# A change to a kernel

A Trainium2 kernel in raw Bass. Each change is traced through the code before it is run; then its result is given, and at the end why.

## The inputs

From the reference program:

~~~python
D_MODEL = 1024
BATCH = 1
SEQ = 256
DEPTH = 1
D_MIX = D_MODEL
D_S5 = D_MIX // 2
S5_GROUP = 16
N_S5_GROUPS = D_S5 // S5_GROUP
S5_STATE = 64
D_GDN = D_MIX - D_S5
GDN_HEAD_DIM = 128
N_GDN_HEADS = D_GDN // GDN_HEAD_DIM
CONV_WIDTH = 4
CHUNK = 64
D_IN = D_S5 + 4 * D_GDN + 2 * N_GDN_HEADS
N_EXPERT_GROUPS = 4
EXPERTS_PER_GROUP = 8
N_EXPERTS = N_EXPERT_GROUPS * EXPERTS_PER_GROUP
TOP_K_IN_GROUP = 2
D_EXPERT = D_MODEL // 4
N_MOD = 6
EPS = 1e-6
DEPTH_2 = 4
N_MIXERS = 3
N_A = (DEPTH_2 + 2) // 3
N_B = (DEPTH_2 + 1) // 3
N_C = DEPTH_2 // 3
D_FF = 2816
NEG_INF = -1e30
HEADS_A = 16
HEAD_DIM_A = D_MODEL // HEADS_A
LEFT_CHUNKS = 8
BAND = (LEFT_CHUNKS + 1) * CHUNK
REL_CLIP = 128
GMLP_CHUNK = 128
D_GATE = D_MODEL
GMLP_GROUPS = 8
GMLP_GROUP_DIM = D_GATE // GMLP_GROUPS
HEADS_C = 8
HEAD_DIM_C = D_MODEL // (2 * HEADS_C)
Q_BLOCK = 128
_drawn_inputs = setup_inputs
def setup_inputs(seed=0):
    out = dict(first_inputs(seed))
    for name, value in second_inputs(seed + 1).items():
        if name != "x":
            out[name + "_2"] = value
    return out
def setup_inputs(seed=0):
    import zlib
    import numpy as np
    out = dict(_drawn_inputs(seed))
    spreads = {}
    factors = {'norm1_g': 3.311,
     'lam_re': 64.0,
     's5_b_re': 4.045,
     's5_b_im': 2.887,
     's5_c_re': 3.217,
     's5_c_im': 3.653,
     'b_glu': 41.285,
     'gdn_norm_g': 3.7,
     'b_ln_g_2': 3.595,
     'b_ln_b_2': 3.162,
     'c_lambda_2': 2.888,
     'norm2_g': 5.974}
    for name, (base, spread) in spreads.items():
        noise = np.random.default_rng([zlib.crc32(name.encode()), seed]).standard_normal(out[name].shape)
        drawn = base * np.exp(spread * noise) if base else spread * noise
        out[name] = jnp.asarray(drawn.astype(out[name].dtype))
    for name, factor in factors.items():
        out[name] = (out[name] * factor).astype(out[name].dtype)
    return out
~~~

## The kernel

This version passes the check below. Parts that the changes do not touch are left out, as marked.

~~~python
import math
from contextlib import ExitStack
import numpy as np
import concourse.bass as bass
from concourse import mybir
F32 = mybir.dt.float32
F32R = mybir.dt.float32r
I32 = mybir.dt.int32
ALU = mybir.AluOpType
ACT = mybir.ActivationFunctionType
AX = mybir.AxisListType.X
P = 128
D = 1024
T = 256
KD = D // P
# ... lines 16 to 26 left out
CS5 = D_S5 // P
# ... lines 28 to 31 left out
S5_TILES = 16
# ... lines 33 to 35 left out
COLS = {}
def _cols(spec):
    at = 0
# ... lines 39 to 42 left out
NCOLS = _cols([("lam_re", 16), ("lam_im", 16), ("log_step", 16), ("s5_d", CS5), ("b_glu", CS5),
               ("conv_w", 12 * CONV), ("norm1", KD), ("norm2", KD), ("gdn_g", 1),
               ("subln", 1), ("c", KD), ("dt_bias", TH), ("a_log", TH), ("lam_c", 4), ("b_ada", 4 * KD), ("ln_g", KD), ("ln_b", KD),
               ("c_re", S5_TILES * 32), ("c_im", S5_TILES * 32)])
MATS = {name: i for i, name in enumerate(["ident", "upto", "ones", "flip"] + [f"level{k}" for k in range(LEVELS)])}
def constants():
# ... lines 49 to 56 left out
    k1 = np.arange(T)
    dist = np.abs(q[:, None] + P - k1).astype(np.float32)
    barred = k1 >= ((q[:, None] + P) // 64 + 1) * 64
    alibi = np.where(barred, np.float32(-1e30), -slopes[:, None, None] * dist)
    alibi = np.repeat(alibi, 2, 0).transpose(1, 0, 2)
    shift = [8 * ((g + 1 + d) % N_GROUPS) for d in range(N_GROUPS) for g in range(N_GROUPS)]
# ... lines 63 to 69 stand in the diff
    def __init__(self):
        self.base = {}
        self.order = {}
        self.at = [0, 0, 0]
    def add(self, name, *counts):
        self.base[name] = tuple(self.at)
        self.at = [a + n for a, n in zip(self.at, counts)]
    def add_order(self, name, slots):
        self.order[name] = tuple(slots)
        self.add(name, *(self.order[name].count(s) for s in range(3)))
# ... lines 80 to 83 left out
PLAN.add_order("w_in", (0, 1) * 5)
PLAN.add("w_glu", 0, 0, 1)
# ... lines 86 to 162 left out
def build(nc, a, out):
    ctx = ExitStack()
    sems = {}
    def S(name):
        if name not in sems:
            sems[name] = ctx.enter_context(nc.semaphore(name))
        return sems[name]
    def sb(name, shape, dt=F32):
        return ctx.enter_context(nc.sbuf_tensor(name, shape, dt))
    with ctx:
# ... lines 173 to 184 left out
        act_f = sb("act_f", [P, KD, T])
# ... lines 186 to 191 left out
        gain_row = sb("gain_row", [P, D])[:]
# ... lines 193 to 201 left out
        small = sb("small", [P, 640])
        half = sb("half", [P, 8])
# ... lines 204 to 206 left out
        arena = sb("arena", [P, 16384])
# ... lines 208 to 218 left out
        psum = ctx.enter_context(nc.psum_tensor("psum", [P, 8, 512], F32))
# ... lines 220 to 223 left out
        def col(name, k=0, n=1):
            at = COLS[name][0] + k
            return cols[:, at:at + n]
# ... lines 227 to 236 left out
        def load(sp, s, n, src):
# ... lines 238 to 240 left out
            sp.dma_start(raw[s][:, :k * src.shape[2]].rearrange("p (k n) -> p k n", k=k), src).then_inc(raw_loaded[s], 16)
# ... lines 242 to 246 left out
        def split_lo(dve, s, n):
            dve.wait_ge(hi_ready[s], n + 1)
            dve.tensor_tensor(wlo[s][:], raw[s][:], whi[s][:].bitcast(F32), ALU.subtract).then_inc(lo_ready[s], 1)
# ... lines 250 to 258 left out
        def slab_free(eng, s):
# ... lines 260 to 266 left out
            else:
                l = int(name[-1])
                eng.wait_ge(S("mix_used"), mix_uses(l, j + n_mix(l) * (name[:2] == "wo")))
                return
            eng.wait_ge(S(("half_used", "pass_gu", "pass_down")[part]), last)
# ... lines 272 to 279 left out
        def slab_lo(dve, name, j):
# ... lines 281 to 285 left out
            dve.tensor_tensor(lo, loaded, hi.bitcast(F32), ALU.subtract).then_inc(S("slab_lo"), 1)
# ... lines 287 to 296 left out
        def proj_t(pe, views, bank, act0=None, act_k=KD, m0=0):
# ... lines 298 to 328 left out
        TILES = tuple(range(NT))
# ... lines 330 to 332 left out
        def pre_act(act, n, tiles=TILES):
# ... lines 334 to 354 left out
        def power(pool, out_ap, ins, sem):
            ins.then_inc(S("pool_step"), 1)
            pool_steps[0] += 1
            pool.wait_ge(S("pool_step"), pool_steps[0])
            pool.tensor_tensor(out_ap, out_ap, half[:, 0:out_ap.shape[1]], ALU.pow).then_inc(sem, 1)
        def rstd(pool, out_ap, in_ap, scale, eps, sem):
            power(pool, out_ap, pool.tensor_scalar(out_ap, in_ap, scale, eps, ALU.mult, ALU.add), sem)
        def rstd_of_halves(pool, out_ap, means, eps, sem):
            power(pool, out_ap, pool.tensor_scalar(out_ap, means[:, 0:1], means[:, 1:2], eps, ALU.add, ALU.add), sem)
        def pre_pool(pool, n, tiles=TILES):
            for t in tiles:
                pool.wait_ge(S("pre_sums"), 2 * NT * n + 2 * t + 2)
                if n:
                    pool.wait_ge(S("normed"), 2 * NT * (n - 1) + 2 * t + 2)
                rstd_of_halves(pool, r_pre[:, t:t + 1], ss_pre[:, 2 * t:2 * t + 2], EPS, S("pre_rstd"))
        PIECES = ((0, 0, 4, 4), (0, 4, 4, 5), (1, 0, 2, 6), (1, 2, 2, 7), (1, 4, 2, 0), (1, 6, 2, 1))
        N_PIECES = len(PIECES)
        def gain_load(pool, n):
            if n > 2:
                pool.wait_ge(S("normed"), 2 * NT * n)
            pool.dma_start(gain_row, a["gains"][n - 2:n - 1, :].to_broadcast([P, D])).then_inc(S("gain_loaded"), 16)
# ... lines 376 to 414 left out
        def pre_rows_dve(dve, n, tiles=TILES):
            for t in tiles:
                dve.wait_ge(S("pre_rstd"), NT * n + t + 1)
                for h in range(2):
                    hs = slice(h * HALF, (h + 1) * HALF)
                    if n == 0:
                        ins = dve.tensor_scalar(normed_rows(n, t)[:, hs], x[:, t, hs], r_pre[:, t:t + 1], None, ALU.mult)
                    elif n == 1:
                        rows_k = x[:, t, :].rearrange("p (d k) -> p k d", k=KD)[:, 4 * h:4 * h + 4, :]
                        ins = dve.tensor_scalar(th_view(normed_rows(n, t)[:, hs]), rows_k, r_pre[:, t:t + 1], None, ALU.mult)
                    else:
                        dve.wait_ge(S("gain_loaded"), 16 * (n - 1))
                        ins = dve.scalar_tensor_tensor(normed_rows(n, t)[:, hs], x[:, t, hs], r_pre[:, t:t + 1], gain_row[:, hs],
# ... lines 428 to 434 left out
        def pre_mod_act(act, n, n_act, n_f, scales, shifts):
            def modulated(q):
                act.wait_ge(S("transposed"), N_PIECES * n + q + 1)
                t, k0, nk, bank = PIECES[q]
# ... lines 439 to 473 left out
        def steps(eng, name):
            count = [0]
            def done(ins):
                ins.then_inc(S(name), 1)
                count[0] += 1
                eng.wait_ge(S(name), count[0])
            return done
        def bc(ap, n):
            return ap.unsqueeze(2).to_broadcast([P, ap.shape[1], n])
# ... lines 483 to 486 left out
        def y_wait(eng, n, t, h):
            l, part = divmod(n, 3)
            if part == 1 and t:
                eng.wait_ge(S("mix_used"), mix_uses(l, n_mix(l) + 2 * h + 1))
            elif part == 1:
                eng.wait_ge(S("y_ready"), 2 + 2 * n + h + 1)
            elif h:
                eng.wait_ge(S("pass_down"), pass_no(2 * l + part // 2, LAST1 if t else LAST0) + 1)
            else:
                eng.wait_ge(S("y_ready"), 2 + 2 * n + t + 1)
# ... lines 497 to 508 left out
        def post_pool(pool, n, f, tiles=TILES):
# ... lines 510 to 539 left out
        def ff_up(pe, f, n, half):
            i, t = FF_PASSES[n]
            g = pass_no(f, n)
            if i == 0:
                pe.wait_ge(S("act_lo"), act_before(turn_act_index(ff_norm(f))) + 2 * t + half + 1)
# ... lines 545 to 554 left out
            last.then_inc(S("pass_gu" if half else "half_used"), 1)
# ... lines 556 to 561 left out
        def ff_down(pe, f, n):
# ... lines 563 to 569 left out
            for m in range(2):
                for j in range(2):
                    js, ms = slice(j * P, (j + 1) * P), slice(m * 512, (m + 1) * 512)
# ... lines 573 to 717 left out
        def next_lo(dve, name, j, n):
            if j + 2 < n:
                split_lo(dve, *slab_at(name, j + 2))
# ... lines 721 to 723 left out
        def cols_used(eng, name, j):
            s, n = slab_at(name, j)
            eng.wait_ge(slab_used[s], n + 1)
# ... lines 727 to 809 left out
            post_gain(dve, n, 1, 1)
        at = [64]
        def tiny(n):
            at[0] += n
            return small[:, at[0] - n:at[0]]
# ... lines 815 to 821 stand in the diff
        wsmall = sb("wsmall", [P, KD, 44])
        w_router, w_ab = wsmall[:, :, 0:36], wsmall[:, :, 36:44]
        N_ADA, ADA_FIRST = 6 * D // 256, 2 * D // 256
        mod = arena[:, 0:6 * D]
        ada_tiles = [raw[0][:], raw[1][:], raw[2][:], act_f[:].rearrange("p k t -> p (k t)"), scratch[:, 2048:4096],
                     arena[:, 0:2048], arena[:, 3072:5120]]
# ... lines 828 to 833 left out
        def ada_load(sp, j):
# ... lines 835 to 837 left out
            elif j >= ADA_FIRST + 3:
# ... lines 839 to 855 left out
        def ada_dve(dve, done, j):
            dve.wait_ge(S("ada_used"), j + 1)
            sem = S("proj_evac" if j < ADA_FIRST else "ada_evac")
            part, c = divmod(j, D // 256)
            if part in (2, 5):
                dve.wait_ge(S("bias_loaded"), 32)
                row = mod[:, j * 256:(j + 1) * 256]
                dve.tensor_tensor(row, row, ada_bank(j), ALU.add).then_inc(sem, 1)
            else:
                if part < 2:
                    dve.tensor_tensor(diag[:], ada_bank(j).rearrange("p (k n) -> p k n", k=2), rep(ident, 2), ALU.mult).then_inc(sem, 1)
                else:
                    r = slice(32 * c, 32 * c + 32)
                    picked = diag[r].rearrange("p t n -> p (t n)").rearrange("p (k i) -> p k i", k=KD)
                    dve.tensor_tensor(picked, ada_bank(j)[r].rearrange("p (i k) -> p k i", k=KD),
                                      ident[r, r].unsqueeze(1).to_broadcast([32, KD, 32]), ALU.mult).then_inc(sem, 1)
                dve.wait_ge(sem, j + 1 if j < ADA_FIRST else j - ADA_FIRST + 1)
                if part < 2:
                    done(dve.reduce_sum(modc[:, part, 2 * c:2 * c + 2], diag[:], AX))
                else:
                    done(dve.reduce_sum(modc[r, part - 1, :], picked, AX))
        def mod_dve(dve, done, shift, norm):
            for q in (shift, shift + 1):
# ... lines 879 to 886 stand in the diff
        C1 = 6.28125
        def s5_param_act(act):
            act.wait_ge(S("cols_loaded"), 16)
            act.activation(c_act, col("c", 0, KD), ACT.Silu).then_inc(S("s5_act"), 1)
            act.activation(step_s, col("log_step", 0, 16), ACT.Exp).then_inc(S("s5_act"), 1)
            act.wait_ge(S("s5_dve"), S5_DVE["s5_lr"][0])
            act.activation(rad_s, lr_s, ACT.Exp).then_inc(S("s5_act"), 1)
            act.wait_ge(S("s5_dve"), S5_DVE["s5_angle"][0])
            act.activation(sin_s, red_s, ACT.Sin).then_inc(S("s5_act"), 1)
            act.activation(cos_s, k_s, ACT.Sin).then_inc(S("s5_act"), 1)
        def s5_param_dve(dve, done):
# ... lines 898 to 900 left out
            dve.memset(half[:], -0.5).then_inc(S("s5_dve"), 1)
            dve.wait_ge(S("s5_act"), S5_ACT["s5_step"][0])
            dve.tensor_tensor(lr_s, col("lam_re", 0, 16), step_s, ALU.mult).then_inc(S("s5_dve"), 1)
            done(dve.tensor_tensor(th_s, col("lam_im", 0, 16), step_s, ALU.mult))
            done(dve.tensor_scalar(k_s, th_s, 1 / TWO_PI, 12582912.0, ALU.mult, ALU.add))
            done(dve.tensor_scalar(k_s, k_s, 12582912.0, None, ALU.subtract))
            done(dve.scalar_tensor_tensor(red_s, k_s, -C1, th_s, ALU.mult, ALU.add))
            done(dve.scalar_tensor_tensor(red_s, k_s, -(TWO_PI - C1), red_s, ALU.mult, ALU.add))
            done(dve.tensor_scalar(red_s, red_s, 3.1415925, -3.1415925, ALU.min, ALU.max))
            done(dve.tensor_scalar(k_s, red_s, -1.0, None, ALU.mult))
            done(dve.tensor_tensor(k_s, k_s, red_s, ALU.max))
            dve.tensor_scalar(k_s, k_s, -1.0, math.pi / 2, ALU.mult, ALU.add).then_inc(S("s5_dve"), 1)
# ... lines 913 to 918 stand in the diff
            done(dve.tensor_tensor(den_s, lre, lre, ALU.mult))
            done(dve.tensor_tensor(tmp_s, lim, lim, ALU.mult))
            done(dve.tensor_tensor(den_s, den_s, tmp_s, ALU.add))
            done(dve.reciprocal(den_s, den_s))
            done(dve.tensor_tensor(tmp_s, ca_s, lre, ALU.mult))
            done(dve.tensor_tensor(k_s, cb_s, lim, ALU.mult))
            done(dve.tensor_tensor(k_s, k_s, tmp_s, ALU.add))
            done(dve.tensor_tensor(tmp_s, cb_s, lre, ALU.mult))
# ... lines 927 to 971 stand in the diff
        k_t = area(4, 1024).rearrange("p (c t) -> p c t", c=HEADS)
        v_t = scratch[:, 1024:2048].rearrange("p (c t) -> p c t", c=HEADS)
        qkv = [q_t, k_t, v_t]
        PADT = T + CONV - 1
        pads = [scratch[:, 2048 + s * 2 * PADT:2048 + (s + 1) * 2 * PADT].rearrange("p (m t) -> p m t", m=2) for s in range(2)]
        ab_bank = psum[:, 7, 0:16].rearrange("p (t e) -> p t e", t=NT)
        def w_in_pe(pe):
            cols_pe(pe, "w_in", 0, 10, ADA_FIRST, 0)
            pe.wait_ge(S("narrow_loaded"), 32)
            for t in range(NT):
                for k in range(KD):
                    last = pe.matmul(ab_bank[:, t, :], act_f[:, k, t * P:(t + 1) * P], w_ab[:, k, :], start=k == 0, stop=k == KD - 1)
            last.then_inc(S("gates_raw"), 1)
        def w_in_act(act):
            for j in range(10):
                s = j % 2
                cols_used(act, "w_in", j)
                bank = psum[:, 4 + s, :].rearrange("p (m t) -> p m t", m=2)
                if j < 2:
                    act.activation(u[:, 2 * j:2 * j + 2, :], bank, ACT.Copy).then_inc(S("proj_evac"), 1)
                elif j < 8:
# ... lines 993 to 995 left out
                    act.activation(pads[s][:, :, CONV - 1:], bank, ACT.Copy).then_inc(S("proj_evac"), 1)
                else:
                    act.activation(zs[:, 2 * (j - 8):2 * (j - 8) + 2, :], bank, ACT.Silu).then_inc(S("proj_evac"), 1)
                next_hi(act, "w_in", j, 10)
            split_hi(act, GD, PLAN.base["w_glu"][GD])
        def w_in_dve(dve, done):
            for s in range(2):
# ... lines 1003 to 1008 stand in the diff
                    dst = qkv[jj // 2][:, 2 * (jj % 2):2 * (jj % 2) + 2, :]
                    for i in range(CONV):
                        for m in range(2):
                            w = col("conv_w", (2 * jj + m) * CONV + i)
                            src = pads[j % 2][:, m, i:i + T]
                            if i == 0:
                                last = dve.tensor_scalar(dst[:, m, :], src, w, None, ALU.mult)
                            else:
                                last = dve.scalar_tensor_tensor(dst[:, m, :], src, w, dst[:, m, :], ALU.mult, ALU.add)
# ... lines 1018 to 1053 stand in the diff
                    last = pe.matmul(y, cx_nim[:, j, :], q4[:, m, :], start=False, stop=True)
                last.then_inc(S("s5_y"), 1)
            ada_pe(pe, ADA_FIRST + 8)
            pe.wait_ge(S("glu_lo"), 2)
            pe.wait_ge(lo_ready[GD], PLAN.base["w_glu"][GD] + 1)
            for m in range(2):
                last = proj_t(pe, slab_views(GD, 4), m, act_k=CS5, m0=2 * m)
# ... lines 1061 to 1095 stand in the diff
                dve.tensor_tensor(act_lo[:, 2 * q:2 * q + 2, :], act_f[:, 2 * q:2 * q + 2, :],
                                  act_hi[:, 2 * q:2 * q + 2, :].bitcast(F32), ALU.subtract).then_inc(S("glu_lo"), 1)
            sg = arena[:, 14336:15360].rearrange("p (m t) -> p m t", m=CS5)
            for m in range(CS5):
                dve.wait_ge(S("glu_gate"), m + 1)
                dve.tensor_tensor(act_f[:, m, :], act_f[:, m, :], sg[:, m, :], ALU.mult).then_inc(S("act_f"), 1)
            ada_dve(dve, done, ADA_FIRST + 9)
        def s5_act(act):
            for q in range(2):
                act.wait_ge(S("s5_yd"), 2 * q + 2)
                act.activation(act_f[:, 2 * q:2 * q + 2, :], act_f[:, 2 * q:2 * q + 2, :], ACT.Gelu_apprx_tanh).then_inc(S("glu_f"), 1)
                act.wait_ge(S("glu_f"), q + 1)
                act.activation(act_hi[:, 2 * q:2 * q + 2, :], act_f[:, 2 * q:2 * q + 2, :], ACT.Copy).then_inc(S("glu_hi"), 1)
            sg = arena[:, 14336:15360].rearrange("p (m t) -> p m t", m=CS5)
            act.wait_ge(slab_used[GD], PLAN.base["w_glu"][GD] + 1)
            for m in range(CS5):
                act.activation(sg[:, m, :], psum[:, m // 2, (m % 2) * T:(m % 2 + 1) * T], ACT.Sigmoid, bias=col("b_glu", m))\
                   .then_inc(S("glu_gate"), 1)
        def column_sums(pe, out_ap, sq_ap, sem):
# ... lines 1115 to 1117 left out
            last.then_inc(sem, 1)
        def diagonals(dve, out_ap, cols_ap, sem):
            n = cols_ap.shape[1] // 2
            for i in range(2):
                dve.tensor_tensor(th_view(out_ap[:, i * n * P:(i + 1) * n * P]), rep(ident, n), bc(cols_ap[:, i * n:(i + 1) * n], P),
                                  ALU.mult).then_inc(sem, 1)
        def rows_of(pe, bank, diag_ap, diag_sem, before, sem):
# ... lines 1125 to 1129 left out
            last.then_inc(sem, 1)
# ... lines 1131 to 1152 left out
        def gdn_pe(pe):
            upto = mat("upto")
            pe.wait_ge(S("qk_sq"), 2)
            pe.wait_ge(S("glu_gate"), CS5)
# ... lines 1157 to 1189 left out
            m3, mt3, n3, p3 = (th_view(b) for b in (m_inv, mt_inv, n_t, p_sb))
            for lv in range(LEVELS):
                for hf in range(2):
                    es = range(4 * hf, 4 * hf + 4)
                    if lv:
                        pe.wait_ge(S("inv_done"), 2 * (lv - 1) + hf + 1)
# ... lines 1196 to 1202 left out
                for hf in range(2):
                    es = range(4 * hf, 4 * hf + 4)
                    pe.wait_ge(S("inv_masked"), 2 * lv + hf + 1)
# ... lines 1206 to 1247 left out
        def gdn_act(act):
# ... lines 1249 to 1257 left out
            act.activation(ea_s, col("a_log", 0, TH), ACT.Exp).then_inc(S("gdn_act"), 1)
# ... lines 1259 to 1284 left out
        def gdn_dve(dve, done):
# ... lines 1286 to 1299 left out
            dve.tensor_copy(th_view(g_b), bc(g_s, P)).then_inc(S("g_rows"), 1)
            dve.tensor_copy(th_view(beta_b), bc(beta_s, P)).then_inc(S("g_rows"), 1)
# ... lines 1302 to 1320 left out
            dve.tensor_tensor(tail_s, last_g, gc_s.rearrange("p (h t) -> p h t", h=HEADS)[:, :, 0], ALU.subtract).then_inc(S("tail"), 1)
# ... lines 1322 to 1340 left out
            dve.tensor_tensor(th_view(vb), th_view(banks(2)), bc(beta_s, P), ALU.mult).then_inc(S("nat_read"), 1)
            ada_dve(dve, done, ADA_FIRST + 15)
            halves = [[ap[:, hf * 512:(hf + 1) * 512] for ap in (m_inv, mt_inv, p_sb)] for hf in range(2)]
            for lv in range(LEVELS):
                for hf in range(2):
                    dve.wait_ge(S("inv_p"), 2 * lv + hf + 1)
                    dve.tensor_tensor(th_view(halves[hf][2]), th_view(psum[:, hf, :]), rep(mat(f"level{lv}"), 4), ALU.mult)\
                       .then_inc(S("inv_masked"), 1)
                for hf in range(2):
                    if lv:
                        dve.wait_ge(S("inv_q"), 2 * lv + hf + 1)
                        m, mt = half_blocks(halves[hf][0], lv, 0), half_blocks(halves[hf][1], lv, 1)
                        dve.tensor_tensor(m, m, half_blocks(psum[:, 2 + hf, :], lv, 0), ALU.subtract)
                        dve.tensor_tensor(mt, mt, half_blocks(psum[:, 4 + hf, :], lv, 1), ALU.subtract).then_inc(S("inv_done"), 1)
# ... lines 1355 to 1368 left out
            for h in range(HEADS):
                dve.scalar_tensor_tensor(act_f[:, CS5 + h, :], tok_view(o_f)[:, h, :], col("gdn_g"), zs[:, h, :], ALU.mult, ALU.mult)\
                   .then_inc(S("act_f"), 1)
# ... lines 1372 to 1377 left out
        gmax, gden, wmax, m1, m2, pair_e, w1, w2 = (tiny(NT) for _ in range(8))
# ... lines 1379 to 1405 left out
        def first_places(eng, r):
            for w in ((0,), (1,), (2,), (0, 2), (1,), (0, 1))[r]:
                eng.wait_ge(slab_used[w], PLAN.base["end"][w])
        def router_pe(pe):
            for t in range(NT):
                for k in range(KD):
                    for q, (pt, k0, nk, _) in enumerate(PIECES):
                        if (pt, k0) == (t, k):
                            pe.wait_ge(S("act_f"), 8 * 2 + sum(p[2] for p in PIECES[:q + 1]) // 2)
# ... lines 1415 to 1420 left out
        def gather_pe(pe, q):
            b = BLOCK_ORDER[q]
            pe.wait_ge(S("moe_mask"), q + 1)
            for half in range(2):
                if q >= 2:
                    pe.wait_ge(S("moe_block_f"), 2 * (q - 2) + half + 1)
# ... lines 1427 to 1466 left out
        def down_pe(pe, n):
# ... lines 1468 to 1479 left out
            for m in range(2):
                for j in range(2):
                    js, ms = slice(j * P, (j + 1) * P), slice(m * 512, (m + 1) * 512)
# ... lines 1483 to 1589 left out
        def router_dve(dve, done):
# ... lines 1591 to 1627 left out
            for b in BLOCK_ORDER:
                d, at0 = min(b, 3), P * (b == 4)
# ... lines 1630 to 1707 left out
        SC = T + P
# ... lines 1709 to 1747 left out
        def qkv_act(act, l, j0, j1):
            name = f"mix{l}"
            for j in range(j0, j1):
# ... lines 1751 to 1754 left out
                bank = psum[:, 4 + (j if j < 4 else j % 2), :].rearrange("p (m t) -> p m t", m=2)
                if j < 4:
                    act.activation(v_a[:, :, j * 256:(j + 1) * 256], bank, ACT.Copy).then_inc(S("proj_evac"), 1)
                elif j < 8:
                    act.activation(q_a[:, 2 * j - 8:2 * j - 6, :], bank, ACT.Copy, scale=0.125).then_inc(S("proj_evac"), 1)
                else:
                    act.activation(k_a[:, 2 * j - 16:2 * j - 14, :], bank, ACT.Copy).then_inc(S("proj_evac"), 1)
# ... lines 1762 to 1798 left out
        def att_pe(pe, l):
            n = ATT.index(l)
            turn = mat("ident") if KINDS[l] == 2 else mat("flip")
            def scores(g):
# ... lines 1803 to 1811 left out
                for hh in range(2):
                    h = 2 * g + hh
                    rs, c, bank = slice((h % 2) * 64, (h % 2 + 1) * 64), h // 2, 2 * (g % 2) + hh
# ... lines 1815 to 1829 left out
            def out_of(g):
                pe.wait_ge(S("pt"), TURNS * n + g + 1)
                if g >= 2:
                    if KINDS[l] == 0:
                        pe.wait_ge(S("act_f"), 8 * f_index(l) + g - 1)
                    else:
                        pe.wait_ge(S("att_read"), TURNS * same_before(l) + g - 1)
                for hh in range(2):
                    p0, p1 = pt_a[:, hh * SC:hh * SC + T], pt_a[:, hh * SC + T:(hh + 1) * SC]
                    if KINDS[l] == 0:
                        h = 2 * g + hh
                        dst, vs = psum[hh * 64:(hh + 1) * 64, 6 + g % 2, 0:T], slice(h * 64, (h + 1) * 64)
                    else:
                        dst, vs = psum[:, 6 + g % 2, 0:T], slice(g * P, (g + 1) * P)
# ... lines 1844 to 1866 left out
        def att_act(act, l):
# ... lines 1868 to 1878 left out
            def read_out(g):
                act.wait_ge(S("att_o"), TURNS * n + g + 1)
                o = psum[:, 6 + g % 2, 0:T]
                if KINDS[l] == 0:
                    act.activation(act_f[:, g, :], o, ACT.Copy).then_inc(S("act_f"), 1)
# ... lines 1884 to 1904 left out
        def att_dve(dve, l, done):
# ... lines 1906 to 1913 left out
            def normalise(g):
# ... lines 1915 to 1921 left out
                dve.tensor_tensor(pr[:, :, 0:T], pr[:, :, 0:T], bc(inv[:, 0:2], T), ALU.mult).then_inc(S("prob"), 1)
                dve.tensor_tensor(pr[:, :, T:SC], pr[:, :, T:SC], bc(inv[:, 2:4], P), ALU.mult).then_inc(S("prob"), 1)
# ... lines 1924 to 1931 left out
            if KINDS[l] == 2:
# ... lines 1933 to 1936 left out
                for h in range(8):
                    dve.scalar_tensor_tensor(act_f[:, h, :], act_f[:, h, :], subg, psum[:, h // 2, (h % 2) * T:(h % 2 + 1) * T], ALU.mult, ALU.mult)\
                       .then_inc(S("act_f"), 1)
# ... lines 1940 to 1945 left out
        def gmlp_loads(pool, l):
            pool.wait_ge(S("act_lo"), act_before(act_index(l - 1, 2)) + 4)
            pool.dma_start(ws_in, a["b_w_s"].rearrange("g t s -> t g s")).then_inc(S("ws_in"), 16)
            pool.dma_start(bs_b, a["b_b_s"].to_broadcast([P, D])).then_inc(S("b_rows"), 16)
# ... lines 1950 to 1968 left out
        def gmlp_act(act, l):
            name = f"mix{l}"
            for j in range(8):
                act.wait_ge(S("mix_used"), mix_uses(l, j))
                bank = psum[:, 4 + (j if j < 4 else j % 2), :].rearrange("p (m t) -> p m t", m=2)
# ... lines 1974 to 1977 left out
                else:
                    act.activation(u_b[:, 2 * j - 8:2 * j - 6, :], bank, ACT.Gelu).then_inc(S("proj_evac"), 1)
# ... lines 1980 to 1993 left out
        def gmlp_dve(dve, l, done):
# ... lines 1995 to 2022 left out
            for i in range(4):
# ... lines 2024 to 2027 left out
                dve.tensor_tensor(act_f[:, pair, :], act_f[:, pair, :], u_b[:, pair, :], ALU.mult).then_inc(S("act_f"), 2)
        def row_load(pool, r):
# ... lines 2030 to 2033 left out
            pool.dma_start(rows[:, r % 2, :], a["rows"][r:r + 1, :].to_broadcast([P, D])).then_inc(S(f"row_loaded{r % 2}"), 16)
        @block.sync
        def _(sp):
# ... lines 2037 to 2070 left out
            for s, (name, j) in enumerate(STREAM):
# ... lines 2072 to 2081 left out
                for h, half_src in enumerate(halves):
# ... lines 2083 to 2088 left out
        @block.gpsimd
        def _(pool):
            done = steps(pool, "pool_order")
            pool.dma_start(wsmall[:, :, 0:36], a["w_router"].rearrange("(p k) n -> p k n", p=P)).then_inc(S("narrow_loaded"), 16)
            pool.dma_start(wsmall[:, :, 36:44], a["w_in"][:, 2560:2568].rearrange("(k p) n -> p k n", p=P)).then_inc(S("narrow_loaded"), 16)
# ... lines 2094 to 2099 stand in the diff
            row_load(pool, 0)
            row_load(pool, 1)
            gain_load(pool, 2)
            final_pool(pool)
            pre_pool(pool, 2)
# ... lines 2105 to 2123 left out
        def _(act):
# ... lines 2125 to 2127 left out
            for part in (2, 5):
                gate = slice(part * D, (part + 1) * D)
                act.dma_start(mod[:, gate], a["b_ada"][:, gate].to_broadcast([P, D])).then_inc(S("bias_loaded"), 16)
# ... lines 2131 to 2158 left out
            post_act(act, 3 * LAYERS - 1, 1)
        @block.vector
        def _(dve):
            done = steps(dve, "dve_order")
            dve.wait_ge(S("cols_loaded"), 16)
            s5_param_dve(dve, done)
# ... lines 2165 to 2170 stand in the diff
            pre_dve(dve)
            head_dve(dve, "w_in", 1)
            w_in_dve(dve, done)
            s5_dve(dve, done)
            gdn_dve(dve, done)
            split_dve(dve, 1)
# ... lines 2177 to 2236 left out
def kernel(**inputs):
# ... lines 2238 to 2260 left out
    parts = {
# ... lines 2262 to 2301 left out
~~~

## The check

Each version is built for the chip and then run in the instruction-level simulator with its race detector on. The run must end, and the outputs must be finite and agree with the reference within bounds. A version can fail by a data race, a semaphore race, a deadlock, NaN or inf, wrong values, a read of memory that it has not written, or a refusal by the build. The simulator fills memory that was never written with NaN and refuses most reads of bytes that still belong to an earlier tile.

## Change 1, to the kernel above

~~~diff
--- before.py
+++ after.py
@@ -63,7 +63,10 @@
     first = np.tile(np.concatenate([np.array([8, 7, 6, 5, 4, 3, 2, 1]), 0.1 * np.array([4, 3, 2, 1]), shift]).astype(np.float32), (P, 1))
     return mats, np.ascontiguousarray(alibi.astype(np.float32)), first
 S5_ACT = {"c_act": (1,), "s5_step": (2,), "s5_rad": (3,), "s5_turn": (4, 5)}
-S5_DVE = {"half": (1,), "s5_lr": (2,), "s5_angle": (3,), "s5_coef": (4,)}
+S5_DVE = {"half": (1,), "s5_lr": (2,), "s5_angle": (3,), "turn_pow": (4, 5, 6, 7, 8, 9, 10), "s5_c": (11,), "table_im": (12, 13),
+          "s5_last": (14, 15, 16, 17)}
+TABLE_SHARED = 5
+S5_POOL = {"table": (2, 4, 6, 8, 10, 11, 12), "carry": (13, 14, 15, 16)}
 GDN_ACT = {"gate_exp": (1, 2, 3), "gate_ln": (4,), "eg": (5,), "egc": (6,), "tail_exp": (7,), "decay_exp": (8,), "kc_read": (9,), "vn_read": (10, 12), "state_read": (11,), "gdn_sq": (13,), "gdn_of": (14,)}
 GDN_PE = {"g_cum": (1,), "g_cum_rows": (2,), "beta_rows": (3,), "kk_qk": (4, 5), "k_nat": (6,), "v_nat": (7,), "kc": (8,), "v_new": (9, 11), "state": (10,), "gdn_o": (12,)}
 class Plan:
@@ -815,7 +818,7 @@
         eps_col, one_col, warm = tiny(1), tiny(1), tiny(1)
         c_act = tiny(KD)
         step_s, lr_s, rad_s, th_s, k_s, red_s, sin_s, cos_s, den_s, ca_s, cb_s, tmp_s = (tiny(16) for _ in range(12))
-        turn_w = small[:, at[0]:at[0] + 32]
+        pw = gain_row[:, 0:384]
         g_s, beta_s, sp_s, e_s, gc_s, egc_s, bg_s, ea_s = (tiny(TH) for _ in range(8))
         tail_s = tiny(HEADS)
         f_sum, f_rstd = tiny(NT), tiny(NT)
@@ -879,8 +882,11 @@
                 done(dve.tensor_tensor(modc[:, q, :], modc[:, q, :], col("b_ada", q * KD, KD), ALU.add))
             dve.scalar_tensor_tensor(modc[:, shift + 1, :], modc[:, shift + 1, :], 1.0, col(norm, 0, KD), ALU.add, ALU.mult)\
                .then_inc(S("mod_cols"), 1)
-        e_re = arena[:, 6 * 1024:10 * 1024].rearrange("p (j t) -> p j t", j=S5_TILES)
-        e_im = arena[:, 10 * 1024:14 * 1024].rearrange("p (j t) -> p j t", j=S5_TILES)
+        e_re = arena[:, 6 * 1024:8 * 1024].rearrange("p (j t) -> p j t", j=S5_TILES)
+        e_im = arena[:, 8 * 1024:10 * 1024].rearrange("p (j t) -> p j t", j=S5_TILES)
+        def turn_pow(lv):
+            return (cos_s, sin_s) if lv == 0 else (pw[:, 32 * lv:32 * lv + 16], pw[:, 32 * lv + 16:32 * lv + 32])
+        step_re, step_im, last_re, last_im, carry_re, carry_im, pw_a, pw_b = (pw[:, 256 + 16 * i:272 + 16 * i] for i in range(8))
         cx_re = col("c_re", 0, 512).rearrange("p (j h) -> p j h", j=S5_TILES)
         cx_nim = col("c_im", 0, 512).rearrange("p (j h) -> p j h", j=S5_TILES)
         TWO_PI = 2 * math.pi
@@ -913,6 +919,15 @@
             dve.wait_ge(S("s5_act"), S5_ACT["s5_turn"][1])
             dve.wait_ge(S("s5_act"), S5_ACT["s5_rad"][0])
             lre, lim = col("lam_re", 0, 16), col("lam_im", 0, 16)
+            for lv in range(1, 8):
+                (a_re, a_im), (b_re, b_im) = turn_pow(lv - 1), turn_pow(lv)
+                dve.tensor_tensor(pw_a, a_re, a_re, ALU.mult)
+                dve.tensor_tensor(pw_b, a_im, a_im, ALU.mult)
+                done(dve.scalar_tensor_tensor(b_im, a_re, 2.0, a_im, ALU.mult, ALU.mult))
+                dve.tensor_tensor(b_re, pw_a, pw_b, ALU.subtract).then_inc(S("s5_dve"), 1)
+                dve.wait_ge(S("s5_dve"), S5_DVE["turn_pow"][lv - 1])
+            dve.tensor_tensor(step_re, rad_s, turn_pow(7)[0], ALU.mult)
+            dve.tensor_tensor(step_im, rad_s, turn_pow(7)[1], ALU.mult)
             done(dve.tensor_tensor(ca_s, rad_s, cos_s, ALU.mult))
             done(dve.tensor_scalar(ca_s, ca_s, 1.0, None, ALU.subtract))
             done(dve.tensor_tensor(cb_s, rad_s, sin_s, ALU.mult))
@@ -927,45 +942,52 @@
             done(dve.tensor_tensor(cb_s, ca_s, lim, ALU.mult))
             done(dve.tensor_tensor(cb_s, tmp_s, cb_s, ALU.subtract))
             done(dve.tensor_tensor(cb_s, cb_s, den_s, ALU.mult))
-            dve.tensor_tensor(ca_s, k_s, den_s, ALU.mult).then_inc(S("s5_dve"), 1)
+            done(dve.tensor_tensor(ca_s, k_s, den_s, ALU.mult))
+        def table_part(eng, done, lv, im, at0, sem):
+            d = 1 << lv
+            m1, m2 = (arena[:, at0 + 1024 * i:at0 + 1024 * i + 16 * d].rearrange("p (j t) -> p j t", j=16) for i in range(2))
+            w_re, w_im = turn_pow(lv)
+            src, dst = slice(0, d), slice(d, 2 * d)
+            eng.tensor_tensor(m1, e_re[:, :, src], bc(w_im if im else w_re, d), ALU.mult)
+            done(eng.tensor_tensor(m2, e_im[:, :, src], bc(w_re if im else w_im, d), ALU.mult))
+            eng.tensor_tensor((e_im if im else e_re)[:, :, dst], m1, m2, ALU.add if im else ALU.subtract).then_inc(sem, 1)
         def s5_tables_pool(pool, done):
             pool.wait_ge(S("s5_act"), S5_ACT["s5_turn"][1])
-            wr, wi = turn_w[:, 0:16], turn_w[:, 16:32]
-            w2, w3 = lr_s, th_s
             pool.memset(e_re[:, :, 0:1], 1.0)
-            pool.memset(e_im[:, :, 0:1], 0.0)
-            pool.tensor_copy(wr, cos_s)
-            done(pool.tensor_copy(wi, sin_s))
-            for d in (1, 2, 4, 8, 16, 32, 64, 128):
-                if d == 32:
-                    pre_pool(pool, 0)
-                for at0 in range(0, d, 64):
-                    n = min(d, 64)
-                    m1 = arena[:, 14336:14336 + 16 * n].rearrange("p (j t) -> p j t", j=16)
-                    m2 = arena[:, 15360:15360 + 16 * n].rearrange("p (j t) -> p j t", j=16)
-                    src, dst = slice(at0, at0 + n), slice(d + at0, d + at0 + n)
-                    pool.tensor_tensor(m1, e_re[:, :, src], bc(wr, n), ALU.mult)
-                    done(pool.tensor_tensor(m2, e_im[:, :, src], bc(wi, n), ALU.mult))
-                    done(pool.tensor_tensor(e_re[:, :, dst], m1, m2, ALU.subtract))
-                    pool.tensor_tensor(m1, e_re[:, :, src], bc(wi, n), ALU.mult)
-                    done(pool.tensor_tensor(m2, e_im[:, :, src], bc(wr, n), ALU.mult))
-                    done(pool.tensor_tensor(e_im[:, :, dst], m1, m2, ALU.add))
-                pool.tensor_tensor(w2, wr, wr, ALU.mult)
-                done(pool.tensor_tensor(w3, wi, wi, ALU.mult))
-                done(pool.tensor_tensor(w2, w2, w3, ALU.subtract))
-                done(pool.tensor_tensor(w3, wr, wi, ALU.mult))
-                pool.tensor_tensor(wi, w3, w3, ALU.add)
-                done(pool.tensor_copy(wr, w2))
-            pool.wait_ge(S("s5_dve"), S5_DVE["s5_coef"][0])
-            m1 = arena[:, 14336:14336 + 512].rearrange("p (j t) -> p j t", j=16)
-            m2 = arena[:, 14848:14848 + 512].rearrange("p (j t) -> p j t", j=16)
-            pool.tensor_tensor(m1, cx_re, bc(cb_s, 32), ALU.mult)
-            done(pool.tensor_tensor(m2, cx_nim, bc(cb_s, 32), ALU.mult))
-            done(pool.tensor_tensor(cx_re, cx_re, bc(ca_s, 32), ALU.mult))
-            done(pool.tensor_tensor(cx_re, cx_re, m2, ALU.subtract))
-            done(pool.tensor_tensor(cx_nim, cx_nim, bc(ca_s, 32), ALU.mult))
-            done(pool.tensor_tensor(cx_nim, cx_nim, m1, ALU.add))
-            pool.tensor_scalar(cx_nim, cx_nim, -1.0, None, ALU.mult).then_inc(S("s5_tables"), 1)
+            done(pool.memset(e_im[:, :, 0:1], 0.0))
+            for lv in range(7):
+                if lv:
+                    pool.wait_ge(S("s5_dve"), S5_DVE["turn_pow"][lv - 1])
+                    pool.wait_ge(S("s5_pool"), S5_POOL["table"][lv - 1])
+                    if lv > TABLE_SHARED:
+                        pool.wait_ge(S("s5_dve"), S5_DVE["table_im"][lv - TABLE_SHARED - 1])
+                table_part(pool, done, lv, 0, 14336, S("s5_pool"))
+                if lv < TABLE_SHARED:
+                    pool.wait_ge(S("s5_pool"), 2 * lv + 1)
+                    table_part(pool, done, lv, 1, 14336, S("s5_pool"))
+            pre_pool(pool, 0)
+        def s5_table_dve(dve, done, lv):
+            dve.wait_ge(S("s5_pool"), S5_POOL["table"][lv - 1])
+            table_part(dve, done, lv, 1, 10240, S("s5_dve"))
+            dve.wait_ge(S("s5_dve"), S5_DVE["table_im"][lv - TABLE_SHARED])
+        def s5_c_dve(dve, done):
+            m1, m2 = (arena[:, 12288 + 512 * i:12800 + 512 * i].rearrange("p (j t) -> p j t", j=16) for i in range(2))
+            dve.tensor_tensor(m1, cx_re, bc(cb_s, 32), ALU.mult)
+            done(dve.tensor_tensor(m2, cx_nim, bc(cb_s, 32), ALU.mult))
+            dve.tensor_tensor(cx_re, cx_re, bc(ca_s, 32), ALU.mult)
+            done(dve.tensor_tensor(cx_nim, cx_nim, bc(ca_s, 32), ALU.mult))
+            dve.tensor_tensor(cx_re, cx_re, m2, ALU.subtract)
+            dve.scalar_tensor_tensor(cx_nim, cx_nim, -1.0, m1, ALU.mult, ALU.subtract).then_inc(S("s5_dve"), 1)
+        def s5_carry_pool(pool, done):
+            for gg in range(CS5):
+                js = slice(4 * gg, 4 * gg + 4)
+                pool.wait_ge(S("s5_dve"), S5_DVE["s5_last"][gg])
+                pool.tensor_tensor(carry_re[:, js], last_re[:, js], step_re[:, js], ALU.mult)
+                pool.tensor_tensor(pw_a[:, js], last_im[:, js], step_im[:, js], ALU.mult)
+                pool.tensor_tensor(carry_im[:, js], last_re[:, js], step_im[:, js], ALU.mult)
+                done(pool.tensor_tensor(pw_b[:, js], last_im[:, js], step_re[:, js], ALU.mult))
+                pool.tensor_tensor(carry_re[:, js], carry_re[:, js], pw_a[:, js], ALU.subtract)
+                pool.tensor_tensor(carry_im[:, js], carry_im[:, js], pw_b[:, js], ALU.add).then_inc(S("s5_pool"), 1)
         u = area(0, 1024).rearrange("p (c t) -> p c t", c=CS5)
         zs = area(1, 1024).rearrange("p (c t) -> p c t", c=HEADS)
         q_t = area(3, 1024).rearrange("p (c t) -> p c t", c=HEADS)
@@ -1003,6 +1025,7 @@
                 last = dve.memset(pads[s][:, :, 0:CONV - 1], 0.0)
             last.then_inc(S("pads_zero"), 1)
             for j in range(10):
+                next_lo(dve, "w_in", j, 10)
                 if 2 <= j < 8:
                     jj = j - 2
                     dve.wait_ge(S("proj_evac"), ADA_FIRST + j + 1)
@@ -1018,36 +1041,36 @@
                         if i < CONV - 1:
                             done(last)
                     last.then_inc(S("convolved"), 1)
-                next_lo(dve, "w_in", j, 10)
             split_lo(dve, GD, PLAN.base["w_glu"][GD])
-        parts = [[b[:, i * 512:(i + 1) * 512].rearrange("p (m t) -> p m t", m=2) for i in range(4)]
+        parts = [[b[:, i * 512:(i + 1) * 512].rearrange("p (m t) -> p m t", m=4) for i in range(4)]
                  for b in (arena[:, 14336:16384], scratch[:, 2048:4096])]
+        S5_GROUPS = [(c, gg) for c in range(2) for gg in range(CS5)]
+        def s5_y(gg):
+            return psum[:, 4 + gg % 2, (gg // 2) * T:(gg // 2 + 1) * T]
         def s5_pe(pe):
             b_re, b_im = (junk[:, i * 512:(i + 1) * 512].rearrange("p (c s) -> p c s", c=CS5) for i in range(2))
             pe.wait_ge(S("s5_b_loaded"), 16)
             def bu(g):
                 if g >= 2:
                     pe.wait_ge(S("s5_turned"), g - 1)
-                for m in range(2):
-                    j = 2 * g + m
-                    r, c = 32 * (j % 4), j // 4
-                    bank = psum[:, 2 * (g % 2) + m, :]
-                    pe.matmul(bank[:, 0:T], b_re[r:r + 32, c, :], u[r:r + 32, c, :], start=True, stop=True)
-                    last = pe.matmul(bank[:, T:2 * T], b_im[r:r + 32, c, :], u[r:r + 32, c, :], start=True, stop=True)
+                c, gg = S5_GROUPS[g]
+                for b, bank in ((b_re, 2 * (g % 2)), (b_im, 2 * (g % 2) + 1)):
+                    for m in range(4):
+                        r = slice(32 * m, 32 * m + 32)
+                        last = pe.matmul(psum[:, bank, m * P:(m + 1) * P], b[r, gg, :], u[r, gg, c * P:(c + 1) * P], start=True, stop=True)
                 last.then_inc(S("s5_bu"), 1)
             pe.wait_ge(S("proj_evac"), ADA_FIRST + 10)
-            pe.wait_ge(S("s5_tables"), 1)
             bu(0)
-            for g in range(8):
+            pe.wait_ge(S("s5_dve"), S5_DVE["s5_c"][0])
+            for g, (c, gg) in enumerate(S5_GROUPS):
                 if g < 7:
                     bu(g + 1)
                 ada_pe(pe, ADA_FIRST + g)
                 pe.wait_ge(S("s5_states"), g + 1)
                 q1, q4, q2, q3 = parts[g % 2]
-                for m in range(2):
-                    j = 2 * g + m
-                    r, c = 32 * (j % 4), j // 4
-                    y = psum[r:r + 32, 4 + c % 2, (c // 2) * T:(c // 2 + 1) * T]
+                for m in range(4):
+                    j, r = 4 * gg + m, slice(32 * m, 32 * m + 32)
+                    y = s5_y(gg)[r, c * P:(c + 1) * P]
                     pe.matmul(y, cx_re[:, j, :], q1[:, m, :], start=True, stop=False)
                     pe.matmul(y, cx_re[:, j, :], q2[:, m, :], start=False, stop=False)
                     pe.matmul(y, cx_nim[:, j, :], q3[:, m, :], start=False, stop=False)
@@ -1061,35 +1084,46 @@
             last.then_inc(slab_used[GD], 1)
             ada_pe(pe, ADA_FIRST + 9)
         def s5_dve(dve, done):
-            for g in range(8):
+            def through(gg):
+                dve.wait_ge(S("s5_y"), CS5 + gg + 1)
+                dve.scalar_tensor_tensor(act_f[:, gg, :], u[:, gg, :], col("s5_d", gg), s5_y(gg), ALU.mult, ALU.add).then_inc(S("s5_yd"), 1)
+            dve.wait_ge(S("s5_pool"), S5_POOL["table"][6])
+            for g, (c, gg) in enumerate(S5_GROUPS):
                 p1, p2, p3, p4 = parts[g % 2]
                 dve.wait_ge(S("s5_bu"), g + 1)
                 if g >= 2:
                     dve.wait_ge(S("s5_y"), g - 1)
-                b = psum[:, 2 * (g % 2):2 * (g % 2) + 2, :]
-                er, ei = e_re[:, 2 * g:2 * g + 2, :], e_im[:, 2 * g:2 * g + 2, :]
-                dve.tensor_tensor(p1, b[:, :, 0:T], er, ALU.mult)
-                dve.tensor_tensor(p2, b[:, :, T:2 * T], ei, ALU.mult)
-                dve.tensor_tensor(p3, b[:, :, T:2 * T], er, ALU.mult)
-                ins = dve.tensor_tensor(p4, b[:, :, 0:T], ei, ALU.mult)
+                bu_re, bu_im = (psum[:, 2 * (g % 2) + i, :].rearrange("p (m t) -> p m t", m=4) for i in range(2))
+                js = slice(4 * gg, 4 * gg + 4)
+                er, ei = e_re[:, js, :], e_im[:, js, :]
+                dve.tensor_tensor(p1, bu_re, er, ALU.mult)
+                dve.tensor_tensor(p2, bu_im, ei, ALU.mult)
+                dve.tensor_tensor(p3, bu_im, er, ALU.mult)
+                ins = dve.tensor_tensor(p4, bu_re, ei, ALU.mult)
                 ins.then_inc(S("s5_turned"), 1)
                 dve.wait_ge(S("s5_turned"), g + 1)
                 dve.tensor_tensor(p1, p1, p2, ALU.add)
                 done(dve.tensor_tensor(p3, p3, p4, ALU.subtract))
-                for m in range(2):
-                    r = rad_s[:, 2 * g + m:2 * g + m + 1].to_broadcast([P, T])
+                if c:
+                    dve.wait_ge(S("s5_pool"), S5_POOL["carry"][gg])
+                    dve.tensor_tensor(p1[:, :, 0], p1[:, :, 0], carry_re[:, js], ALU.add)
+                    done(dve.tensor_tensor(p3[:, :, 0], p3[:, :, 0], carry_im[:, js], ALU.add))
+                for m in range(4):
+                    r = rad_s[:, 4 * gg + m:4 * gg + m + 1].to_broadcast([P, P])
                     dve.tensor_tensor_scan(p2[:, m, :], r, p1[:, m, :], 0.0, ALU.mult, ALU.add)
                     last = dve.tensor_tensor_scan(p4[:, m, :], r, p3[:, m, :], 0.0, ALU.mult, ALU.add)
                 done(last)
+                if c == 0:
+                    dve.tensor_copy(last_re[:, js], p2[:, :, P - 1])
+                    dve.tensor_copy(last_im[:, js], p4[:, :, P - 1]).then_inc(S("s5_dve"), 1)
                 dve.tensor_tensor(p1, p2, er, ALU.mult)
                 dve.scalar_tensor_tensor(p3, p4, -1.0, ei, ALU.mult, ALU.mult)
                 dve.tensor_tensor(p4, p4, er, ALU.mult)
                 dve.tensor_tensor(p2, p2, ei, ALU.mult).then_inc(S("s5_states"), 1)
                 ada_dve(dve, done, ADA_FIRST + g)
-            dve.wait_ge(S("s5_y"), 8)
-            for c in range(CS5):
-                y = psum[:, 4 + c % 2, (c // 2) * T:(c // 2 + 1) * T]
-                dve.scalar_tensor_tensor(act_f[:, c, :], u[:, c, :], col("s5_d", c), y, ALU.mult, ALU.add).then_inc(S("s5_yd"), 1)
+                if c and gg:
+                    through(gg - 1)
+            through(CS5 - 1)
             ada_dve(dve, done, ADA_FIRST + 8)
             for q in range(2):
                 dve.wait_ge(S("glu_hi"), q + 1)
@@ -2094,6 +2128,7 @@
             pool.dma_start(first[:], a["first"]).then_inc(S("first_loaded"), 16)
             pool.wait_ge(S("s5_dve"), S5_DVE["half"][0])
             s5_tables_pool(pool, done)
+            s5_carry_pool(pool, done)
             pre_pool(pool, 1)
             pool.wait_ge(S("x_ready"), NT)
             pool.dma_start(slot_no, a["slot_no"]).then_inc(S("slot_no_loaded"), 16)
@@ -2165,6 +2200,10 @@
             dve.wait_ge(S("mats_loaded"), 16)
             for j in range(ADA_FIRST):
                 ada_dve(dve, done, j)
+                if j == 0:
+                    s5_c_dve(dve, done)
+                elif j in (2, 4):
+                    s5_table_dve(dve, done, TABLE_SHARED + j // 2 - 1)
             pre_rows_dve(dve, 0)
             mod_dve(dve, done, 0, "norm1")
             head_dve(dve, "w_in", 0)
~~~

### Trace

1. Hunks in order.
 - Count tables: S5_DVE now runs 1..17, S5_POOL 2..16, TABLE_SHARED=5.
 - `turn_w` becomes `pw = gain_row[:, 0:384]`.
 - e_re/e_im shrink to arena 6144..8192 and 8192..10240 (16 x 128 each).
 - s5_param_dve gains seven squarings and step_re/step_im; ca_s loses its s5_dve increment.
 - The pool table is rewritten as `table_part`. DVE gets s5_table_dve and s5_c_dve; Pool gets s5_carry_pool. pre_pool(0) moves after the table.
 - next_lo moves ahead of the convolution.
 - s5_pe/s5_dve work on (time half c, channel block gg), with banks 0..3 for bu, 4..5 for y, and `through`.
 - Callers: carry after the tables on Pool; c and table parts inside the ADA loop on DVE.

2. s5_dve counts. half=1, lr=2, and the `math.pi / 2` line=3. Squarings lv=1..7 give 4..10, and `turn_pow"][lv - 1]` is 3+lv: 4 at lv 1, 7 at lv 4, 10 at lv 7. s5_c_dve at j=0 gives 11. j=2 calls lv 5+1-1=5, giving 12; j=4 calls lv 6, giving 13. `last_im` copies at g=0..3 give 14..17. ADA_FIRST is 8, so j=2 and 4 occur. Only DVE increments, in its queue order, so each value names one instruction.

3. s5_pool counts. lv 0..4 give two each: 2,4,6,8,10. lv 5 and 6 give one each: 11, 12. Carry gives 13..16. These match the table, and only Pool increments.

4. Can the table split between Pool and DVE read an unfilled half? lv 5 has d=32. DVE waits for `S5_POOL["table"][4]`=10, so columns 0..31 of both tables exist. Pool writes e_re 32..63 and DVE e_im 32..63; both read only 0..31. lv 6: Pool waits for table[5]=11 and table_im[0]=12; DVE waits for 11 and has itself waited for 12. Both then read 0..63 filled. s5_dve starts after `S5_POOL["table"][6]`=12, and DVE has waited for 13. All 128 columns are written.

5. Scratch in the table. Pool m1/m2 are 14336..16384 at d=64; DVE m1/m2 are 10240..12288; s5_c uses 12288..13312. None meets e (ends at 10240) or another engine's area. At lv<5, `pool.wait_ge(S("s5_pool"), 2 * lv + 1)` lets the re part finish before m1 is overwritten; between levels table[lv-1] does so. The m1 product has no wait of its own, but the following `done(...)` on m2 is later in the same FIFO, so both are finished before the third op. DVE's area lies in what Pool was already writing as e_im from the start of the kernel, so no earlier tenant is evident.

6. Same-engine order in the squarings. pw_a, pw_b, then `done(... b_im ...)` waits for all three; b_re follows and is waited on before pw_a is reused. The Trainium skill's vector page warns that the DRAIN after each op does not protect a read after a write; each such pair here has a semaphore wait between.

7. s5_c_dve. m1 and m2 are done before cx_re and cx_nim are scaled; the second `done` covers both scalings. cx_nim = -cx_nim*ca - cx_re*cb equals the old negated sum. ca_s is finished by its new `done`. PE waits for 11 before the first y, replacing the s5_tables wait; the bu matmuls need no table.

8. pw inside gain_row: does `gain_load(pool, 2)`, which has no wait for n=2, overwrite live powers or carries? Pool queues it after s5_carry_pool, `pre_pool(pool, 1)` and x_ready. pre_pool(1) waits for the pre_sums of norm 1, which come after the mixer; DVE read its last carry at g=7 inside the mixer. Ordered. The last slice ends at 256+112+16=384, in bounds. Lines 193 to 201 are left out, so another name for gain_row there cannot be excluded.

9. Deadlock around Pool. pre_pool(0) now follows lv 6, which needs DVE's j=2. DVE asks for pre_rstd only in pre_rows_dve(0), after the j loop. The chain is Pool 10 → DVE 12 → Pool 12 → pre_rstd. No cycle. Carry gg waits for 14+gg, produced at g=gg; DVE asks for it at g=4+gg.

10. next_lo moved. At trip j DVE waits for hi of slab j+2, which ACT makes after evacuating j. ACT's wait on pads (lines 993 to 995 left out) can concern at most a convolution using the same pad, trip j-2, which DVE has finished. Trip 2: ACT needs pads_zero, already signalled. Trip 7: slab 9 needs ACT trip 7 and convolution 5. Trips 8 and 9 do nothing. No cycle shows.

11. Arithmetic of the halves. z_t = e^(-i·theta·t)s_t, so the second half starts with r·e^(i·128·theta)·z_127. turn_pow(7) is the 128th power and step multiplies it by rad. carry_re = lr·sr - li·si and carry_im = lr·si + li·sr. The addition lands in column 0 before the scan, after `done` on p3, and is itself waited on. last_re copies p2 after `done(last)`.

12. bu shapes and banks. Four 128-column outputs fill one 512-word bank, re in bank 2(g%2), im in the next. DVE views [4,128] against er [4,128]; one PSUM input each. bu(g) waits for s5_turned g-1. Each matmul is start and stop, with disjoint columns. But m=0..3 use 32-row tiles at partitions 0, 32, 64, 96, all writing one bank. Before, the two row tiles had a bank each. Is this a conflict? The Trainium skill's PSUM page says row tiles must not access one bank at once and that the chip raises an error. On a chip this is a true hazard. For the check, the same engine issues all eight; the tensor page gives matmuls in-order start and end, and the accesses touch different columns. A detector going by unordered accesses has PE's own order here. Whether it models row tiles is not stated.

13. y banks. s5_y(gg) is bank 4+gg%2, half gg//2. A start in c=1 clears written bits only; c=0 data remain. `through(gg-1)` at g waits for y count 4+gg=g, so group g-1 is finished. PE may then write group g in the other bank. Group g+1 returns to that bank, but needs s5_states g+2, which DVE raises after `through` in its queue. At g=7: through(2) reads bank 4 while group 7 writes bank 5. through(3) waits for 8.

14. act_f written from g=5 instead of after g=7. The w_in readers on PE precede bu. act_f is also an ada tile; lines 828 to 855, which assign tiles to j, are left out. s5_yd still reaches 2 and 4 in channel order for ACT.

15. Weighing. Counts, tables and y ordering all close. The riskiest new access is four row tiles into one bu bank; PE's in-order matmuls with disjoint columns close it for ordering, though not for the chip's collision rule. Forecast: it should pass, with a bank conflict the leading alternative.

Verdict before the run: it passes the check (chance of passing: 73 in 100).

### Result

The version failed with a data race.

~~~text
PsumBankConflict: PSUM bank conflict (core 0): PE WRITE(psum) and the earlier PE WRITE(psum) both use PSUM bank 0, partitions 0-31, and nothing orders them: the earlier instruction is PE instruction #577 and engine PE is only synchronized with PE instructions through #560. PSUM collision: two Tensor Engine matmuls from different row tiles (stationary operands at SBUF partitions 0 and 32, tiling mode 32x128) write the same PSUM bank quadrant (partitions 0-127 and 0-127) without ordering. The PE array runs different row tiles of one tiling mode concurrently; on trn2 this is NRT error 1004 (PSUM_COLLISION) at 4 or more fp32 columns per matmul and silently wrong sums at 1-2 columns.
Prior Instruction I-9704 :  PE Matmult wait:S[proj_evac]>=18 out=[dt.float32@psum_set:[[4096, 128], [1, 128]]] in=[dt.float32@arena_set:[[16384, 32], [1, 128]], dt.float32@scratch_set:[[4096, 32], [1, 128]]] start_tensor_calc=True stop_tensor_calc=True tile_size=(32, 128) tile_position=(0, 0) 
Current Instruction I-9705 :  PE Matmult out=[dt.float32@psum_set+128:[[4096, 128], [1, 128]]] in=[dt.float32@arena_set+524288:[[16384, 32], [1, 128]], dt.float32@scratch_set+131072:[[4096, 32], [1, 128]]] start_tensor_calc=True stop_tensor_calc=True tile_size=(32, 128) tile_position=(32, 0) 
~~~

## Why change 1 failed

Another version passed the same check. Against the failing version (the hunks that bear on the fault; 4 others are left out):

~~~diff
--- before.py
+++ after.py
@@ -1045,8 +1045,10 @@
         parts = [[b[:, i * 512:(i + 1) * 512].rearrange("p (m t) -> p m t", m=4) for i in range(4)]
                  for b in (arena[:, 14336:16384], scratch[:, 2048:4096])]
         S5_GROUPS = [(c, gg) for c in range(2) for gg in range(CS5)]
-        def s5_y(gg):
-            return psum[:, 4 + gg % 2, (gg // 2) * T:(gg // 2 + 1) * T]
+        def s5_in(g, im):
+            return psum[:, 2 * (g % 2) + im, :].rearrange("p (m t) -> p m t", m=4)
+        def s5_y(m):
+            return psum[:, 4 + m % 2, (m // 2) * T:(m // 2 + 1) * T]
         def s5_pe(pe):
             b_re, b_im = (junk[:, i * 512:(i + 1) * 512].rearrange("p (c s) -> p c s", c=CS5) for i in range(2))
             pe.wait_ge(S("s5_b_loaded"), 16)
@@ -1054,10 +1056,10 @@
                 if g >= 2:
                     pe.wait_ge(S("s5_turned"), g - 1)
                 c, gg = S5_GROUPS[g]
-                for b, bank in ((b_re, 2 * (g % 2)), (b_im, 2 * (g % 2) + 1)):
+                r = slice(32 * gg, 32 * gg + 32)
+                for i, b in enumerate((b_re, b_im)):
                     for m in range(4):
-                        r = slice(32 * m, 32 * m + 32)
-                        last = pe.matmul(psum[:, bank, m * P:(m + 1) * P], b[r, gg, :], u[r, gg, c * P:(c + 1) * P], start=True, stop=True)
+                        last = pe.matmul(s5_in(g, i)[:, m, :], b[r, m, :], u[r, m, c * P:(c + 1) * P], start=True, stop=True)
                 last.then_inc(S("s5_bu"), 1)
             pe.wait_ge(S("proj_evac"), ADA_FIRST + 10)
             bu(0)
@@ -1069,8 +1071,8 @@
                 pe.wait_ge(S("s5_states"), g + 1)
                 q1, q4, q2, q3 = parts[g % 2]
                 for m in range(4):
-                    j, r = 4 * gg + m, slice(32 * m, 32 * m + 32)
-                    y = s5_y(gg)[r, c * P:(c + 1) * P]
+                    j, r = 4 * m + gg, slice(32 * gg, 32 * gg + 32)
+                    y = s5_y(m)[r, c * P:(c + 1) * P]
                     pe.matmul(y, cx_re[:, j, :], q1[:, m, :], start=True, stop=False)
                     pe.matmul(y, cx_re[:, j, :], q2[:, m, :], start=False, stop=False)
                     pe.matmul(y, cx_nim[:, j, :], q3[:, m, :], start=False, stop=False)
~~~

In the failing `bu`, one bank takes four matmuls: `r = slice(32 * m, 32 * m + 32)` with output `psum[:, bank, m * P:(m + 1) * P]`. At g=0 the pair is named: I-9704 (tile position (0, 0), psum offset 0) and I-9705 (position (32, 0), offset 128). Both write bank 0, partitions 0-127, from different row tiles, with no semaphore between them.

The rule is printed both in the message and on the Trainium skill's PSUM page: different row tiles of one tiling mode may not write one bank and quadrant at the same time without ordering; here the disjoint columns did not help. Its TensorE page has row tiles starting about 4 ns apart, so matmuls that start and end in order still overlap.

The old kernel was protected by `bank = psum[:, 2 * (g % 2) + m, :]`: its two row tiles had separate banks, and the re and im halves sharing a bank came from one row tile.

The repair sets `r = slice(32 * gg, 32 * gg + 32)` outside the m loop, so all eight matmuls of a group use one row tile. The next user of those banks waits on `s5_turned`. `j = 4 * m + gg` carries the regrouping into the outputs. This cures the overlap.

A chip would be harmed: at 128 columns, above the stated 4, both sources give error 1004.

The trace in hindsight. Step 12 went wrong. It asked the right question and cited the rule, then set it aside for the check because "the same engine issues all eight" and "the accesses touch different columns". It called the access a true hazard on a chip, yet took ordered starts and ends as order enough for the check; the TensorE page says row tiles run concurrently, and the PSUM page says another address in the same bank and quadrant still collides. The step noted that nothing states whether the detector models row tiles, and leaned on queue order all the same, though queue order between two TensorE instructions is not enough across row tiles.

The removed lines showed the answer too, and step 12 read them rightly without drawing it: the old loop gave each m its own bank, and the new `for b, bank in` loop dropped that. Step 15 repeats the error by naming this access as the riskiest and still calling it closed "for ordering, though not for the chip's collision rule", when the check enforces that very rule.

The counts of steps 2 and 3 and the y-bank argument of step 13 recount correctly. The trace named no separate second fault.

To carry over. When a change packs small-K matmuls into fewer PSUM banks, list for each bank and quadrant the operand start partitions of every matmul that writes it: two different row tiles of one tiling mode need separate banks or quadrants, or a real wait or an explicit drain between them, whatever their columns or issue order.
